# A change to a kernel

A Trainium2 kernel in Tile. Each change is traced through the code before it is run; then its result is given, and at the end why.

## The inputs

From the reference program:

~~~python
D_MODEL = 1024
BATCH = 1
SEQ = 512
DEPTH = 1
GDN_HEADS = 8
GDN_DK = 128
GDN_DV = 128
GDN_CONV = 4
GDN_CHUNK = 64
FOX_HEADS = 8
FOX_DH = 128
FOX_BLOCK = 128
D_FF = 4 * D_MODEL
EPS = 1e-6
GDN_QK_W = GDN_HEADS * GDN_DK
GDN_V_W = GDN_HEADS * GDN_DV
FOX_W = FOX_HEADS * FOX_DH
IN_SPLITS = (GDN_QK_W, GDN_QK_W, GDN_V_W, GDN_V_W, GDN_HEADS, GDN_HEADS,
             FOX_W, FOX_W, FOX_W, FOX_HEADS, D_MODEL, D_MODEL)
N_IN = sum(IN_SPLITS)
kernel_name = "hybrid_gdn_fox_gated_merge_block"
_drawn_inputs = setup_inputs
def setup_inputs(seed: int = 0) -> dict:
    key = jax.random.key(seed)
    ks = jax.random.split(key, 20)
    f32 = jnp.float32
    def nrm(k, shape, fan_in):
        return jax.random.normal(k, shape, f32) * (fan_in ** -0.5)
    def gain(k, shape):
        return 1.0 + 0.02 * jax.random.normal(k, shape, f32)
    dt = jnp.exp(jax.random.uniform(ks[5], (DEPTH, GDN_HEADS), f32,
                                    minval=float(np.log(1e-3)), maxval=float(np.log(1e-1))))
    return {
        "x": jax.random.normal(ks[0], (BATCH, SEQ, D_MODEL), f32),
        "norm_mix_g": gain(ks[1], (DEPTH, D_MODEL)),
        "w_in": nrm(ks[2], (DEPTH, D_MODEL, N_IN), D_MODEL),
        "gdn_conv_w": nrm(ks[3], (DEPTH, GDN_CONV, 2 * GDN_QK_W + GDN_V_W), GDN_CONV),
        "gdn_a_log": jnp.log(jax.random.uniform(ks[4], (DEPTH, GDN_HEADS), f32, minval=1.0, maxval=16.0)),
        "gdn_dt_bias": dt + jnp.log(-jnp.expm1(-dt)),
        "gdn_norm_g": gain(ks[6], (DEPTH, GDN_DV)),
        "fox_q_norm_g": gain(ks[7], (DEPTH, FOX_DH)),
        "fox_k_norm_g": gain(ks[8], (DEPTH, FOX_DH)),
        "fox_f_bias": jax.random.uniform(ks[9], (DEPTH, FOX_HEADS), f32, minval=2.0, maxval=6.0),
        "w_proj_gdn": nrm(ks[10], (DEPTH, GDN_V_W, D_MODEL), GDN_V_W),
        "w_proj_fox": nrm(ks[11], (DEPTH, FOX_W, D_MODEL), FOX_W),
        "w_out": nrm(ks[12], (DEPTH, D_MODEL, D_MODEL), D_MODEL),
        "norm_mlp_g": gain(ks[13], (DEPTH, D_MODEL)),
        "w_up": nrm(ks[14], (DEPTH, D_MODEL, D_FF), D_MODEL),
        "w_down": nrm(ks[15], (DEPTH, D_FF, D_MODEL), D_FF),
    }
def setup_inputs(seed=0):
    import zlib
    import numpy as np
    out = dict(_drawn_inputs(seed))
    spreads = {}
    factors = {'norm_mix_g': 4.378,
     'gdn_norm_g': 8.0,
     'fox_q_norm_g': 8.0,
     'fox_k_norm_g': 8.0,
     'norm_mlp_g': 12.158}
    for name, (base, spread) in spreads.items():
        noise = np.random.default_rng([zlib.crc32(name.encode()), seed]).standard_normal(out[name].shape)
        drawn = base * np.exp(spread * noise) if base else spread * noise
        out[name] = __import__('jax').numpy.asarray(drawn.astype(out[name].dtype))
    for name, factor in factors.items():
        out[name] = (out[name] * factor).astype(out[name].dtype)
    return out
~~~

## The kernel

This version passes the check below. Parts that the changes do not touch are left out, as marked.

~~~python
from contextlib import ExitStack
import concourse.bass as bass
import concourse.tile as tile
from concourse import mybir
from concourse.masks import (make_causal_mask, make_identity,
                             make_lower_triangular, make_upper_triangular)
F32 = mybir.dt.float32
F32R = mybir.dt.float32r
AF = mybir.ActivationFunctionType
ALU = mybir.AluOpType
AX = mybir.AxisListType
PSUM = bass.MemoryType.PSUM
DRAM = bass.MemoryType.DRAM
P = 128
T = 512
D = 1024
KT = D // P
H = 8
NCH = T // P
EPS = 1e-6
NPG = 50
NACC = 12
NMM = 3
NZX = 5
DC = 2
NWARM = 10
NZ1 = 5
LA_NEW = 6
LA_RAW = 3
LA_SPLIT = 2
INV_STEP = 2500
def hybrid_block(tc, a, out):
    nc = tc.nc
    ctx = ExitStack()
    cp = ctx.enter_context(tc.tile_pool(name="cp", bufs=1))
    pgp = ctx.enter_context(tc.tile_pool(name="pgp", bufs=NPG))
    wraw = ctx.enter_context(tc.tile_pool(name="wraw", bufs=3))
    whl = ctx.enter_context(tc.tile_pool(name="whl", bufs=4))
    smp = ctx.enter_context(tc.tile_pool(name="smp", bufs=8))
    drp = ctx.enter_context(tc.tile_pool(name="drp", bufs=1, space=DRAM))
    mix = ExitStack()
    cm = mix.enter_context(tc.tile_pool(name="cm", bufs=1))
    rwp = mix.enter_context(tc.tile_pool(name="rwp", bufs=3))
    atp = mix.enter_context(tc.tile_pool(name="atp", bufs=1))
    sbp = mix.enter_context(tc.tile_pool(name="sbp", bufs=1))
    fxp = mix.enter_context(tc.tile_pool(name="fxp", bufs=2))
    psx = ExitStack()
    pmm = psx.enter_context(tc.tile_pool(name="pmm", bufs=NMM, space=PSUM))
    pat = psx.enter_context(tc.tile_pool(name="pat", bufs=8 - NMM, space=PSUM))
    n_names = [0]
    def nm(s):
        n_names[0] += 1
        return f"{s}_{n_names[0]}"
    TAGS = {"junk": 2, "proj": 3}
    TAGS_OF = {"relu": "proj", "z": "proj", "sg": "proj", "sq": "junk"}
    FOX_TAGS = ("bias", "p", "pTs")
    def page(dt=F32, s="pg"):
        if s in FOX_TAGS:
            return fxp.tile([P, T], dt, tag=s, name=nm(s))
        tag = TAGS_OF.get(s, s)
        if tag in TAGS:
            return pgp.tile([P, T], dt, tag=tag, name=nm(s), bufs=TAGS[tag])
        return pgp.tile([P, T], dt, tag="pg", name=nm(s))
    KEEP = ("ones", "expo", "ident", "c_norm_mlp_g", "rs_h", "ss_h")
    def const(shape, s, dt=F32):
        return (cp if s in KEEP else cm).tile(shape, dt, tag=s, name=s)
    def small(n, s="sm"):
        return smp.tile([P, n], F32, tag="sm", name=nm(s))
    def mmps(s="mm"):
        return pmm.tile([P, T], F32, tag="mm", name=nm(s))
    def atps(s="at"):
        return pat.tile([P, T], F32, tag="at", name=nm(s))
    def v3(ap, n):
        return ap.rearrange("p (a b) -> p a b", a=n)
    def bc(ap, n):
        return ap.unsqueeze(2).to_broadcast(list(ap.shape) + [n])
    def cs(c):
        return slice(c * P, (c + 1) * P)
    mm = nc.tensor.matmul
    vec, act, pool = nc.vector, nc.scalar, nc.gpsimd
    def transposes(src, s):
        pt = atps(s)
        for c in range(NCH):
            nc.tensor.transpose(pt[:, cs(c)], src[:, cs(c)], ident)
        return pt
    tasks = []
    def tick():
        for t in list(tasks):
            try:
                next(t)
            except StopIteration:
                tasks.remove(t)
    def finish(*which):
        while any(t in tasks for t in which):
            tick()
    def start(gen):
        tasks.append(gen)
        return gen
    seq = [("w_ab", 0)] + [("w_z", i) for i in range(NZ1)]
    for g in range(2):
        if g:
            seq += [("w_z", i) for i in range(NZ1, H)]
        seq += [("w_gdn", g * 12 + i) for i in range(12)]
        seq += [("w_fox", g * 12 + i) for i in range(12)]
    seq += [("w_ga", i) for i in range(KT)] + [("w_pg", i) for i in range(KT)]
    for i in range(KT):
        seq += [("w_gb", i), ("w_pf", i)]
    NC, NSUB = 4, 2
    ORDER = {"w_o": ("P1", "P5", "P6", "P2", "P3", "P7", "P4"), "w_u": ("P1", "P2", "P5", "P6", "P3", "P7", "P4"),
             "w_d": ("P1", "P5", "P6", "P3", "P7", "P2", "P4")}
    FACTOR = {"P1": (0, None), "P2": (3, None), "P5": (1, "P1"), "P6": (2, "P5"), "P3": (2, None), "P7": (1, "P3"),
              "P4": (3, "P6")}
    def product_units(w, c):
        return [(p, (w, c, s_)) for p in ORDER[w] for s_ in range(NSUB)]
    seq += product_units("w_o", 0)
    for c in range(NC):
        seq += product_units("w_u", c) + product_units("w_d", c)
    raws, units = {}, []
    pos = [0]
    factors = {}
    fresh = [None, None]
    def load(n):
        nme, i = seq[n]
        if nme in FACTOR:
            w, c, s_ = i
            q, old = FACTOR[nme]
            if old is None:
                raw = fresh[s_].tile([P, D], F32, tag="raw", name=nm("draw"))
                nc.sync.dma_start(raw, a[w][c, q, s_])
            else:
                raw = factors[old, i]
                nc.gpsimd.dma_start(raw, a[w][c, q, s_], accum_op=ALU.add)
            factors[nme, i] = raw
            raws[n] = raw, [slice(0, D)]
            return
        w = 256 if nme == "w_ab" else D
        raw = wraw.tile([P, D], F32, tag="raw", name=nm("raw"))
        cuts = [slice(0, 512), slice(512, D)] if 0 < n < 3 else [slice(0, w)]
        for c in cuts:
            nc.sync.dma_start(raw[:, c], a[nme][i][:, c])
        raws[n] = raw, cuts
    def prefetch_raw(n):
        for m in range(pos[0], min(len(seq), n)):
            if m not in raws:
                load(m)
    def prefetch_new(n):
        for m in range(pos[0], min(len(seq), n)):
            if m not in raws and seq[m][0] in FACTOR and FACTOR[seq[m][0]][1] is None and fresh[0]:
                load(m)
    def prefetch_split(n):
        while len(units) < min(len(seq), n):
            raw, cuts = raws[len(units)]
            hi = whl.tile([P, D], F32R, tag="hi", name=nm("hi"))
            if not units:
                h3 = v3(hi[:, 0:512], KT)
                r3 = v3(raw[:, 0:256], KT)
                act.copy(h3[:, :, 0:32], r3)
                vec.tensor_tensor(h3[:, :, 32:64], r3, h3[:, :, 0:32].bitcast(F32), op=ALU.subtract)
                units.append((hi, None))
                continue
            lo = whl.tile([P, D], F32R, tag="lo", name=nm("lo"))
            for c in cuts:
                act.copy(hi[:, c], raw[:, c])
                vec.tensor_tensor(lo[:, c], raw[:, c], hi[:, c].bitcast(F32), op=ALU.subtract)
            units.append((hi, lo))
    def unit(nme):
        n = pos[0]
        assert seq[n][0] == nme, (seq[n], nme)
        pos[0] += 1
        prefetch_raw(n + 1 + LA_RAW)
        prefetch_new(n + 1 + LA_NEW)
        prefetch_split(n + 1 + LA_SPLIT)
        return units[n]
    def dense(nme, rhi, rlo, cols=P):
        hi, lo = unit(nme)
        ps = mmps()
        o = ps[:cols, :]
        for k in range(KT):
            w = hi[:, k * cols:(k + 1) * cols]
            mm(o, w, rhi(k), start=(k == 0), stop=False)
            mm(o, w, rlo(k), start=False, stop=False)
        tick()
        for k in range(KT):
            mm(o, lo[:, k * cols:(k + 1) * cols], rhi(k), start=False, stop=(k == KT - 1))
        return ps
    def split(src, scale=None, dst=None):
        hi, lo = dst or (page(F32R, "hi")[:, :], page(F32R, "lo")[:, :])
        if scale is None:
            act.copy(hi, src)
            vec.tensor_tensor(lo, src, hi.bitcast(F32), op=ALU.subtract)
        else:
            act.activation(hi, src, AF.Copy, scale=scale)
            vec.scalar_tensor_tensor(lo, src, scale, hi.bitcast(F32),
                                     op0=ALU.mult, op1=ALU.subtract)
        return hi, lo
    ones = const([P, P], "ones")
    vec.memset(ones, 1.0)
    warm = const([P, 1], "warm")
    act.copy(warm, ones[:, 0:1])
    expo = const([P, 16], "expo")
    vec.memset(expo, -0.5)
# ... lines 202 to 204 left out
    for _ in range(NWARM):
        mm(pw[:, 0:P], ones, ones, start=True, stop=True)
    def small_in(name, shape, eng=None):
        t = const(shape, "c_" + name)
        (eng or nc.sync).dma_start(t, a[name])
        return t
    def small_row(name, n):
        t = const([P, n], "c_" + name)
        nc.sync.dma_start(t, a[name].partition_broadcast(P))
        return t
    mix_g = small_in("norm_mix_g", [P, KT], nc.gpsimd)
    xt = [page(s="x") for _ in range(KT)]
    for k in range(KT):
        nc.sync.dma_start(xt[k], a["xT"][k])
        if k < 2:
# ... lines 220 to 227 left out
    fk_g = small_in("fox_k_norm_g", [P, 1])
    mlp_g = small_in("norm_mlp_g", [P, KT])
    upper = const([P, P], "upper")
    make_upper_triangular(nc, upper, diag=True)
# ... lines 232 to 238 left out
    for b in range(4):
        act.copy(blk_id[b * 32:(b + 1) * 32, :], ident[b * 32:(b + 1) * 32, b * 32:(b + 1) * 32])
    fqs = const([P, 1], "fqs")
    pool.tensor_scalar(fqs, fq_g, float(P) ** -0.5, None, op0=ALU.mult)
    def rsq(dst, src):
        pool.tensor_tensor(dst, src, expo[:, 0:src.shape[-1]], op=ALU.pow)
    def sumsq(sqs):
        pss = atps("ss")
        for c in range(NCH):
            mm(pss[:, c * 64:(c + 1) * 64], sqs[:, cs(c)], ones[:, 0:64], start=True, stop=True)
        return pss
    def inv_rms(pss, rs, rb):
        for c in range(NCH):
            vec.tensor_scalar(rs[:, c:c + 1], pss[:, c * 64:c * 64 + 1], 1.0 / D, EPS, op0=ALU.mult, op1=ALU.add)
        rsq(rs, rs)
        yield
        prb = atps("rb")
        for c in range(NCH):
            mm(prb[:, cs(c)], rs[:, c:c + 1].to_broadcast([P, P]), ident, start=True, stop=True)
        act.copy(rb, prb)
    uhi, ulo = [page(F32R, "uhi") for _ in range(KT)], [page(F32R, "ulo") for _ in range(KT)]
    rs = const([P, NCH], "rs")
    rb = const([P, T], "rb")
    def xh(k):
        return xs[k][0]
    def xl(k):
        return xs[k][1]
    def uh(k):
        return uhi[k][:, :]
    def ul(k):
        return ulo[k][:, :]
    xs = []
    early = [(atp, "AT", 4), (sbp, "sub", 2)]
    spots = []
    for pool_, tag, n in early:
        t = pool_.tile([P, n * T], F32R, tag=tag, name=nm("xs"))
        spots += [t[:, i * T:(i + 1) * T] for i in range(n)]
    sqs = page(s="proj")
    for k in range(KT):
        xs.append(split(xt[k], mix_g[:, k:k + 1], dst=spots[2 * k:2 * k + 2] if k < 3 else None))
        if k < 2:
            prefetch_split(2 + k)
        sq = page(s="sq") if k else sqs
        act.activation(sq, xt[k], AF.Square)
        if k:
            vec.tensor_tensor(sqs, sqs, sq, op=ALU.add)
    first = [unit("w_ab"), unit("w_z"), unit("w_z")]
    fps = [mmps() for _ in first]
    for k in range(KT):
        w = first[0][0][:, k * 64:(k + 1) * 64]
        mm(fps[0][:64, :], w, xh(k), start=(k == 0), stop=False)
        mm(fps[0][:64, :], w, xl(k), start=False, stop=(k == KT - 1))
        for (hi, lo), o in zip(first[1:], fps[1:]):
            mm(o, hi[:, cs(k)], xh(k), start=(k == 0), stop=False)
            mm(o, hi[:, cs(k)], xl(k), start=False, stop=False)
            mm(o, lo[:, cs(k)], xh(k), start=False, stop=(k == KT - 1))
    pss = sumsq(sqs)
    def normalise():
        for k in range(KT):
            pool.tensor_tensor(xt[k], xt[k], rb, op=ALU.mult)
            split(xt[k], mix_g[:, k:k + 1], dst=(uh(k), ul(k)))
            if k % 2:
                yield
# ... lines 302 to 309 left out
    rowd = drp.tile([3, NCH, H, P], F32, tag="rowd", name="rowd")
    def rowc(t):
        return t[:, :].unsqueeze(1).to_broadcast([P, NCH, H])
    def gates(ps):
        abT = page(s="abT")
        act.copy(abT[:64, :], ps[:64, :])
        yield from inv_rms(pss, rs, rb)
        start(normalise())
# ... lines 318 to 330 left out
        ee = const([P, NCH, 16], "ee")
        vec.scalar_tensor_tensor(ee, yy, -1.0, yy, op0=ALU.mult, op1=ALU.min)
        act.activation(ee, ee, AF.Exp)
        yield
        vec.tensor_scalar(beta, beta, 1.0, None, op0=ALU.add)
        vec.reciprocal(beta, beta)
        zz = const([P, NCH, 16], "zz")
        vec.tensor_scalar(zz, ee, 2.0, None, op0=ALU.add)
        vec.reciprocal(zz, zz)
        vec.tensor_tensor(zz, zz, ee, op=ALU.mult)
        vec.tensor_tensor(ee, zz, zz, op=ALU.mult)
# ... lines 342 to 345 left out
        vec.scalar_tensor_tensor(pp, pp, 1.0, zz, op0=ALU.add, op1=ALU.mult)
        vec.tensor_scalar(yy, yy, 0.0, None, op0=ALU.max)
        vec.scalar_tensor_tensor(gf, pp, 2.0, yy, op0=ALU.mult, op1=ALU.add)
        vec.scalar_tensor_tensor(gf[:, :, 0:8], gf[:, :, 0:8], -1.0, rowc(aexp), op0=ALU.mult, op1=ALU.mult)
        vec.tensor_scalar(gf[:, :, 8:16], gf[:, :, 8:16], -1.0, None, op0=ALU.mult)
        act.copy(ghi, gf[:, :, 0:8])
        vec.tensor_tensor(glo, gf[:, :, 0:8], ghi[:, :, :].bitcast(F32), op=ALU.subtract)
        yield
        pc = atps("cum")
# ... lines 355 to 375 left out
        nc.sync.dma_start(rowd[:, :, :, :].rearrange("k c h t -> (k c h) t"), rowsT)
        vec.tensor_tensor(kds, tot[:, :, 0:8], cum[:, :, 0:8], op=ALU.subtract)
        act.activation(kds, kds, AF.Exp)
        act.activation(dec, tot[:, :, 0:8], AF.Exp)
        vec.scalar_tensor_tensor(nbe, beta, -1.0, rows[:, 0], op0=ALU.mult, op1=ALU.mult)
    def row_tile(src, v=None):
        t = rwp.tile([P, T], F32, tag="row", name=nm("row"))
        nc.sync.dma_start(v3(t[:, :], NCH) if v else t, src)
        return t
    def row_page(kind, h):
        return row_tile(rowd[kind, :, h, :].partition_broadcast(P), True)
    G = 4
    NI = G * NCH
    B = 32
    ssqa = const([P, NCH, H], "ssqa")
    omd = drp.tile([H, P, T], F32, tag="omd", name="omd")
    obd = drp.tile([H, P, T], F32, tag="obd", name="obd")
    def uppers(shape=(P, NCH, P)):
        return upper[:, :].unsqueeze(1).to_broadcast(list(shape))
    def decays(g, box, after=None):
        while after is not None and after in tasks:
            yield
        hs = range(g * G, g * G + G)
# ... lines 399 to 417 left out
        for h in hs:
            br = row_page(1, h)
            eb = page(s="eb")
            pool.tensor_tensor(eb, box[h][0], br, op=ALU.mult)
            box[h].append(eb)
            yield
    def project(h, j):
        ps = dense("w_gdn", uh, ul)
        cw = convw[:, h * 3 + j, :]
        y = page(s="conv")
        act.activation(y, ps, AF.Copy, scale=cw[:, 3:4])
        for i in (2, 1, 0):
            s = 3 - i
            vec.scalar_tensor_tensor(y[:, s:], ps[:, :T - s], cw[:, i:i + 1], y[:, s:],
                                     op0=ALU.mult, op1=ALU.add)
        act.activation(y, y, AF.Silu)
        return y
    def head(h, AT, q, k, v, box, res):
        pk = transposes(k, "ktm")
        junk = page(s="junk")
# ... lines 438 to 454 left out
        kT = page(s="kT")
        act.copy(kT, pk2)
        yield
        while len(box.get(h, ())) < 2:
            yield
        em, eb = box[h]
# ... lines 461 to 472 left out
        vec.tensor_tensor(am, pkq, em, op=ALU.mult)
        pool.tensor_tensor(q, q, er, op=ALU.mult)
        res[hi_] = (kT, q, kn, vb, am)
    HB = B // 2
    x_id = const([P, B * HB], "x_id")
    def invert(AT):
        bl = [slice(b * B, (b + 1) * B) for b in range(4)]
        dg = page(s="dg")
        for b in range(4):
            act.copy(v3(dg[bl[b], :], NI), AT[bl[b], :, bl[b]])
        yield
        E_ = sbp.tile([P, B * B], F32, tag="sub", name=nm("E"))
        vec.transpose(E_[:, :].rearrange("p (c d i) -> p c d i", c=B, d=2),
                      dg[:, :].rearrange("p (i c) -> p c i", i=NI).unsqueeze(2).to_broadcast([P, B, 2, NI]))
        X_ = page(s="X")
# ... lines 488 to 492 left out
        for j in range(B - 1):
            r, n = B - 1 - j, j // 2 + 1
            tmp = smp.tile([P, 144], F32, tag="tmp", name=nm("tmp"), bufs=2)
            t3 = tmp[:, 0:r * n].rearrange("p (a b) -> p a b", a=r)
            vec.tensor_tensor(t3, E3[:, j + 1:, j:j + 1].to_broadcast([P, r, n]),
                              X3[:, j:j + 1, 0:n].to_broadcast([P, r, n]), op=ALU.mult)
            vec.tensor_tensor(X3[:, j + 1:, 0:n], X3[:, j + 1:, 0:n], t3, op=ALU.subtract)
            w += 2 * (130 + r * n)
            if w > INV_STEP:
# ... lines 502 to 506 left out
        XT = page(s="XT")
# ... lines 508 to 510 left out
        X2 = sbp.tile([P, NI, 64], F32, tag="sub", name=nm("X2"))
        pool.memset(X2[0:32, :, 32:64], 0.0)
        act.copy(X2[0:32, :, 0:32], Xd3[0:32, :, :])
        act.copy(X2[32:64, :, 32:64], Xd3[32:64, :, :])
        yield
        qs = page(s="Q")
        for p in range(2):
            b0, b1 = bl[2 * p], bl[2 * p + 1]
            pq = atps("Qp")
            for i in range(NI):
                mm(pq[b1, i * B:(i + 1) * B], AT[b0, i, b1], Xd3[b0, i, :], start=True, stop=True)
            (vec.tensor_copy if p else act.copy)(qs[b1, :], pq[b1, :])
        for b in range(4):
            act.copy(AT[bl[b], :, bl[b]], XT3[bl[b], :, :])
        yield
        for p in range(2):
            b0, b1 = bl[2 * p], bl[2 * p + 1]
            pq = atps("Tp")
            for i in range(NI):
                mm(pq[b0, i * B:(i + 1) * B], qs[b1, i * B:(i + 1) * B], XT3[b1, i, :], start=True, stop=True)
            act.mul(AT[b0, :, b1], v3(pq[b0, :], NI), -1.0)
        pq = atps("Tq")
        for i in range(NI):
            mm(pq[bl[1], i * B:(i + 1) * B], XT3[bl[1], i, :], qs[bl[1], i * B:(i + 1) * B], start=True, stop=True)
        vec.tensor_scalar(X2[bl[1], :, 0:32], v3(pq[bl[1], :], NI), -1.0, None, op0=ALU.mult)
        yield
# ... lines 537 to 552 left out
    def scan(g, AT, hd):
        st = None
        for c in range(NCH):
# ... lines 556 to 568 left out
            vn = page(s="vn")
            act.copy(vn, pv)
            yield
            if c < NCH - 1:
# ... lines 573 to 576 left out
                if c == 0:
                    vec.tensor_copy(sn, pS)
                else:
                    for i in range(G):
                        vec.scalar_tensor_tensor(sn[:, cs(i)], st[:, cs(i)], dec[:, c, g * G + i:g * G + i + 1],
# ... lines 582 to 587 left out
            om = page(s="om")
            act.copy(om, po)
            junk = page(s="junk")
            act.activation(junk, om, AF.Square)
# ... lines 592 to 602 left out
    def group_chain(g, AT, hd, heads):
        while any(t in tasks for t in heads):
            yield
        yield from invert(AT)
        yield from scan(g, AT, hd)
    def gdn_group(g, box):
        AT = atp.tile([P, NI, P], F32, tag="AT", name=nm("AT"))
        hd = [None] * G
        hts = []
        for i in range(G):
            h = g * G + i
            ys = []
            for j in range(3):
                ys.append(project(h, j))
                tick()
            hts.append(start(head(h, AT, *ys, box, hd)))
        return start(group_chain(g, AT, hd, hts))
    fq = []
    hold = [False]
    def fox_worker():
        done = 0
        while done < H:
            if done >= len(fq):
                yield
                continue
            if hold[0]:
                yield
                continue
            h, qk, vt = fq[done]
            done += 1
            sq = small(16, "fss")
            for half in range(2):
# ... lines 635 to 656 left out
            yield
            while not vt:
                yield
            po = None
            st = {}
            for step in range(NCH + 2):
# ... lines 663 to 681 left out
                if 0 <= i < NCH:
# ... lines 683 to 689 left out
                    pTs = page(s="pTs")
                    act.copy(pTs[:, :n], pT[:, :n])
                    st[i] = pTs
                i = step - 2
                if 0 <= i < NCH:
                    if po is None:
                        po = atps("fo")
                    for c in range(i + 1):
                        mm(po[:, cs(i)], vt[0][:, cs(c)], st[i][:, cs(c)], start=(c == 0), stop=(c == i))
                yield
            o = page(s="ob")
            act.copy(o, po)
            nc.sync.dma_start(obd[h], o)
    def fox_pair(hp):
        vts = ([], [])
        for pn in range(3):
            us = [unit("w_fox"), unit("w_fox")]
            pg2 = [page(s="fqk"), page(s="fqk")]
            for t2 in range(2):
                ps = mmps("fx")
                for tb in (2 * t2, 2 * t2 + 1):
                    o = ps[:, (tb % 2) * 256:(tb % 2 + 1) * 256]
                    for k in range(KT):
                        w = us[k // 4][0][:, (k % 4) * 256:(k % 4 + 1) * 256]
                        mm(o, uhi[k][:, cs(tb)], w, start=(k == 0), stop=False)
                        mm(o, ulo[k][:, cs(tb)], w, start=False, stop=False)
                    for k in range(KT):
                        mm(o, uhi[k][:, cs(tb)], us[k // 4][1][:, (k % 4) * 256:(k % 4 + 1) * 256], start=False,
                           stop=(k == KT - 1))
                    if tb % 2 == 0:
                        tick()
                if pn < 2:
                    act.copy(pg2[t2], ps)
                else:
                    for j in range(2):
                        (vec.tensor_copy if j else act.copy)(
                            v3(pg2[j][:, 2 * t2 * P:(2 * t2 + 2) * P], 2), v3(ps[:, :], 2)[:, :, cs(j)])
                tick()
            if pn < 2:
                fq.append((2 * hp + pn, pg2, vts[pn]))
            else:
                vts[0].append(pg2[0])
                vts[1].append(pg2[1])
    gt = start(gates(fps[0]))
    tick()
    tick()
    zd = drp.tile([H, P, T], F32, tag="zd", name="zd")
    def zgate(h):
        if h < 2:
            ps = fps[1 + h]
        elif h < NZX:
            ps = dense("w_z", xh, xl)
        else:
            ps = dense("w_z", uh, ul)
        z = page(s="proj")
        if h < NZX:
            vec.tensor_tensor(z, ps, rb, op=ALU.mult)
            ps = z
        act.activation(z, ps, AF.Silu)
        nc.sync.dma_start(zd[h], z)
        tick()
    for h in range(NZ1):
        zgate(h)
    box = {}
    start(decays(0, box, gt))
    fw = start(fox_worker())
    ch0 = gdn_group(0, box)
    fox_pair(0)
    fox_pair(1)
    start(decays(1, box, ch0))
    for h in range(NZ1, H):
        zgate(h)
    hold[0] = True
    ch1 = gdn_group(1, box)
    hold[0] = False
    fox_pair(2)
    fox_pair(3)
    def lst(ts_, j):
        return lambda k: ts_[k][j]
    oa, sga = [], []
    def gate_gdn():
        zs = []
        for h in range(H):
            z = page(s="z")
            nc.sync.dma_start(z, zd[h])
            zs.append(z)
            if h % 4 == 3:
                yield
        for h in range(H):
            while h >= G and ch1 in tasks:
                yield
            om = row_tile(omd[h])
            yield
            pt = transposes(om, "omT")
            vec.scalar_tensor_tensor(zs[h], pt, gdn_g, zs[h], op0=ALU.mult, op1=ALU.mult)
            oa.append(split(zs[h]))
            yield
    gg = start(gate_gdn())
    for h in range(H):
        ps = dense("w_ga", uh, ul)
        sg = page(s="sga")
        act.copy(sg, ps)
        sga.append(sg)
        tick()
    finish(gg)
    ma = []
    finish(fw)
    for n in range(KT):
        act.activation(sga[n], sga[n], AF.Sigmoid)
    for n in range(KT):
        ps = dense("w_pg", lst(oa, 0), lst(oa, 1))
        vec.tensor_tensor(sga[n], ps, sga[n], op=ALU.mult)
        ma.append(sga[n])
        tick()
    obs = [split(row_tile(obd[h])) for h in range(H)]
    mix.close()
    fresh[:] = [wraw, ctx.enter_context(tc.tile_pool(name="draw", bufs=3))]
    accp = ctx.enter_context(tc.tile_pool(name="accp", bufs=NACC))
    def accpage(s):
        return accp.tile([P, T], F32, tag="acc", name=nm(s))
    def quarters(s):
        return [{(i, j): page(s=s) for j in range(2) for i in range(2)} for _ in range(NSUB)]
    def of_half(pg_, f):
        return pg_[:, f * 256:(f + 1) * 256]
    merged = quarters("m")
    for n in range(KT):
        s_, j, f = n // 4, n // 2 % 2, n % 2
        ps = dense("w_gb", uh, ul)
        sg = page(s="sg")
        act.activation(sg, ps, AF.Sigmoid)
        ps = dense("w_pf", lst(obs, 0), lst(obs, 1))
        vec.tensor_tensor(sg, ps, sg, op=ALU.mult)
        for i in range(2):
            pool.tensor_tensor(of_half(merged[s_][i, j], f), of_half(sg, i), of_half(ma[n], i), op=ALU.add)
    psx.close()
    pat = ctx.enter_context(tc.tile_pool(name="pall", bufs=8, space=PSUM))
    BANKS = {"P1": ("U", True), "P2": ("W", True), "P5": ("V", True), "P6": ("U", False), "P3": ("V", False),
             "P7": ("U", False), "P4": ("U", False)}
    accs = [[accpage("acc") for _ in range(2)] for _ in range(NCH)]
    for tb in range(NCH):
        for l in range(2):
            nc.sync.dma_start(accs[tb][l], a["x"][tb][:, l * T:(l + 1) * T])
    def act_forms(w, qs, res):
        s1 = [None] * NSUB
        for p in ORDER[w]:
            for s_ in range(NSUB):
                q = qs[s_]
                x = {"P1": (0, 0), "P2": (0, 1), "P4": (1, 1)}.get(p)
                if x is not None:
                    x = q[x]
                elif p == "P7":
                    x = q[1, 0]
                    vec.tensor_tensor(x, q[0, 0], x, op=ALU.subtract)
                else:
                    if p == "P5":
                        s1[s_] = accpage("s")
                    x = s1[s_]
                    if p == "P5":
                        vec.tensor_tensor(x, q[1, 0], q[1, 1], op=ALU.subtract)
                    elif p == "P6":
                        vec.tensor_tensor(x, x, q[0, 0], op=ALU.subtract)
                    else:
                        vec.tensor_tensor(x, q[0, 1], x, op=ALU.add)
                hi, lo = page(F32R, "shi"), page(F32R, "slo")
                act.copy(hi, x)
                vec.tensor_tensor(lo, x, hi[:, :].bitcast(F32), op=ALU.subtract)
                res[p, s_] = hi, lo
            yield
    def tokens_product(w, c, gen, forms, done):
        chains, left = {}, {(0, 0): 2, (0, 1): 2, (1, 1): 2, (1, 0): 2 if w == "w_o" else 1}
        def add(i, l, ps, op):
            for t in range(2):
                acc = accs[2 * i + t][l]
                vec.tensor_tensor(acc, acc, ps[t], op=op)
            left[i, l] -= 1
            if not left[i, l]:
                done(i, l)
        for n, p in enumerate(ORDER[w]):
            while len(forms) < NSUB * min(n + 3, len(ORDER[w])):
                next(gen, None)
            b, first = BANKS[p]
            if w == "w_o" and p == "P4":
                b, first = "X", True
            if first:
                chains[b] = [atps("down"), atps("down")]
            ps = chains[b]
            for s_ in range(NSUB):
                whi, wlo = unit(p)
                shi, slo = forms[p, s_]
                for f in range(2):
                    wh, wl = whi[:, f * T:(f + 1) * T], wlo[:, f * T:(f + 1) * T]
                    for t in range(2):
                        k = slice(f * 256 + t * P, f * 256 + (t + 1) * P)
                        last = s_ == NSUB - 1 and f == 1
                        mm(ps[t], shi[:, k], wh, start=first and s_ == 0 and f == 0, stop=False, skip_group_check=True)
                        mm(ps[t], slo[:, k], wh, start=False, stop=False, skip_group_check=True)
                        mm(ps[t], shi[:, k], wl, start=False, stop=last, skip_group_check=True)
                tick()
            if p in ("P1", "P2"):
                add(0, 0, ps, ALU.add)
            elif p == "P5":
                add(1, 1, ps, ALU.add)
            elif p == "P6":
                add(0, 1, ps, ALU.subtract)
            elif p == "P3":
                add(0, 1, ps, ALU.add)
            elif p == "P7":
                if w == "w_o":
                    add(1, 0, ps, ALU.add)
                add(1, 1, ps, ALU.subtract)
            else:
                add(1, 0, ps, ALU.add)
    hq = quarters("hq")
    hforms = {}
    hgen = act_forms("w_u", hq, hforms)
    rs_h = const([P, NCH], "rs_h")
    ss_h = const([P, NCH, 2], "ss_h")
    def normalise_h(i):
        sl = slice(2 * i, 2 * i + 2)
        for t in range(2):
            for l in range(2):
                junk = page(s="junk")
                act.activation(junk, accs[2 * i + t][l], AF.Square, accum_out=ss_h[:, 2 * i + t, l:l + 1])
        vec.tensor_tensor(rs_h[:, sl], ss_h[:, sl, 0], ss_h[:, sl, 1], op=ALU.add)
        vec.tensor_scalar(rs_h[:, sl], rs_h[:, sl], 1.0 / D, EPS, op0=ALU.mult, op1=ALU.add)
        rsq(rs_h[:, sl], rs_h[:, sl])
        yield
        for l in range(2):
            hn = []
            for t in range(2):
                x = page(s="proj")
                vec.tensor_scalar(x, accs[2 * i + t][l], rs_h[:, 2 * i + t:2 * i + t + 1], None, op0=ALU.mult)
                hn.append(x)
            yield
            for j in range(2):
                pt = atps("hnT")
                for f in range(2):
                    for t in range(2):
                        nc.tensor.transpose(pt[:, f * 256 + t * P:f * 256 + (t + 1) * P], hn[t][:, cs(2 * j + f)], ident)
                for f in range(2):
                    n = 4 * l + 2 * j + f
                    act.activation(of_half(hq[l][i, j], f), of_half(pt, f), AF.Copy, scale=mlp_g[:, n:n + 1])
            yield
        for _ in range(2 if i == 0 else 5):
            next(hgen)
            yield
    ready = [2, 2]
    def h_done(i, l):
        ready[i] -= 1
    def normalise():
        for i in range(2):
            while ready[i]:
                yield
            yield from normalise_h(i)
    ht = start(normalise())
    mforms = {}
    tokens_product("w_o", 0, act_forms("w_o", merged, mforms), mforms, h_done)
    while len(hforms) < 2 * NSUB:
        tick()
    def mlp_up(c):
        qs, chains, forms = quarters("act"), {}, {}
        gen = act_forms("w_d", qs, forms)
        def square(x):
            act.activation(x, x, AF.Square)
        for p in ORDER["w_u"]:
            b, first = BANKS[p]
            if first:
                chains[b] = [atps("up"), atps("up")]
            if p == "P5":
                finish(ht)
                if not forms:
                    next(gen)
            for s_ in range(NSUB):
                whi, wlo = unit(p)
                ps = chains[b][s_]
                for f in range(2):
                    o = of_half(ps, f)
                    for part, wx in ((0, whi), (1, whi), (0, wlo)):
                        for kb in range(4):
                            mm(o, wx[:, (2 * kb + f) * P:(2 * kb + f + 1) * P], of_half(hforms[p, kb // 2][part], kb % 2),
                               start=first and f == 0 and part == 0 and wx is whi and kb == 0, stop=wx is wlo and kb == 3,
                               skip_group_check=True)
                tick()
                q = qs[s_]
                if p == "P1":
                    act.copy(q[0, 0], ps)
                    continue
                elif p == "P2":
                    x = q[0, 0]
                    vec.tensor_tensor(x, x, ps, op=ALU.add)
                elif p == "P5":
                    act.copy(q[1, 1], ps)
                    continue
                elif p == "P6":
                    act.mul(q[0, 1], ps, -1.0)
                    continue
                elif p == "P3":
                    x = q[0, 1]
                    vec.tensor_tensor(x, x, ps, op=ALU.add)
                elif p == "P7":
                    x = q[1, 1]
                    vec.tensor_tensor(x, x, ps, op=ALU.subtract)
                elif p == "P4":
                    x = q[1, 0]
                    act.activation(x, ps, AF.Relu)
                    square(x)
                    continue
                act.activation(x, x, AF.Relu)
                square(x)
        return gen, forms
    def give(i, l):
        for tb in (2 * i, 2 * i + 1):
            nc.sync.dma_start(out[tb][:, l * T:(l + 1) * T], accs[tb][l])
    for c in range(NC):
        tokens_product("w_d", c, *mlp_up(c), give if c == NC - 1 else lambda i, l: None)
    assert not tasks and pos[0] == len(seq)
    ctx.close()
def _layout(inputs):
    import numpy as np
    f = {k: np.asarray(v) for k, v in inputs.items()}
    c = np.ascontiguousarray
    def units(w):
        n = w.shape[1] // P
        return c(w.reshape(KT, P, n, P).transpose(2, 1, 0, 3).reshape(n, P, D))
    w = f["w_in"][0]
    o = {}
    x = f["x"][0]
    o["xT"] = c(x.T.reshape(KT, P, T))
    ab = np.zeros((D, 32), w.dtype)
    ab[:, 0:16] = w[:, 4096:4112]
    ab[:, 16:24] = w[:, 7184:7192]
    o["w_ab"] = c(ab.reshape(KT, P, 32).transpose(1, 0, 2).reshape(1, P, KT * 32))
    qkv = w[:, 0:3072].reshape(D, 3, H, P).transpose(0, 2, 1, 3).reshape(D, 3072)
    o["w_gdn"] = units(qkv)
    o["conv"] = c(f["gdn_conv_w"][0].reshape(4, 3, H, P).transpose(3, 2, 1, 0).reshape(P, 24, 4))
    fx = w[:, 4112:7184].reshape(D, 3, H // 2, 2, P)
    pan = []
    for hp in range(H // 2):
        for j in range(2):
            pan.append(np.concatenate([fx[:, 0, hp, j], fx[:, 1, hp, j]], axis=1))
        pan.append(np.concatenate([fx[:, 2, hp, 0], fx[:, 2, hp, 1]], axis=1))
    pan = np.stack(pan)
    o["w_fox"] = c(pan.reshape(12, 2, 4, P, 256).transpose(0, 1, 3, 2, 4).reshape(24, P, D))
    o["w_z"] = units(w[:, 3072:4096])
    o["w_ga"] = units(w[:, 7192:8216])
    o["w_gb"] = units(w[:, 8216:9240])
    o["w_pg"] = units(f["w_proj_gdn"][0])
    o["w_pf"] = units(f["w_proj_fox"][0])
    quarters = ((0, 0), (0, 1), (1, 1), (1, 0))
    def tokens_quarters(w):
        n = w.shape[0] // D
        wq = w.reshape(n, 2, 2, 2, P, 2, T)
        return c(np.stack([wq[:, :, j, :, :, l] for j, l in quarters], 1).transpose(0, 1, 2, 4, 3, 5)
                 .reshape(n, 4, 2, P, D))
    o["w_o"] = tokens_quarters(f["w_out"][0])
    o["w_d"] = tokens_quarters(f["w_down"][0])
    wq = f["w_up"][0].reshape(2, 2, 2, P, 4, 2, 2, 2, P)
    o["w_u"] = c(np.stack([wq[:, j, :, :, :, :, l] for j, l in quarters], 0)
                 .transpose(4, 0, 5, 3, 1, 2, 6, 7).reshape(4, 4, 2, P, D))
    o["x"] = c(x.reshape(NCH, P, D))
    o["norm_mix_g"] = c(f["norm_mix_g"][0].reshape(KT, P).T)
    o["norm_mlp_g"] = c(f["norm_mlp_g"][0].reshape(KT, P).T)
    o["gdn_a_log"] = c(f["gdn_a_log"][0])
    o["gdn_dt_bias"] = c(f["gdn_dt_bias"][0])
    o["fox_f_bias"] = c(f["fox_f_bias"][0])
    for n in ("gdn_norm_g", "fox_q_norm_g", "fox_k_norm_g"):
        o[n] = c(f[n][0].reshape(P, 1))
    return o
def kernel(**inputs):
    import numpy as np
    import concourse.bacc as _bacc
    from concourse.bass_utils import run_bass_kernel_spmd as _run
    arrays = _layout(inputs)
    nc = _bacc.Bacc("TRN2", target_bir_lowering=False, num_devices=1)
    aps = {n: nc.dram_tensor(n, v.shape, mybir.dt.from_np(v.dtype), kind="ExternalInput").ap()
           for n, v in arrays.items()}
    out = nc.dram_tensor("out", (NCH, P, D), F32, kind="ExternalOutput").ap()
# ... lines 1067 to 1071 left out
~~~

## The check

Each version is built for the chip and then run in the instruction-level simulator with its race detector on. The run must end, and the outputs must be finite and agree with the reference within bounds. A version can fail by a data race, a semaphore race, a deadlock, NaN or inf, wrong values, a read of memory that it has not written, or a refusal by the build. The simulator fills memory that was never written with NaN and refuses most reads of bytes that still belong to an earlier tile. Tile gives a tile its slot at its first write; tiles of one tag take their slots in the order in which the code first writes them, while other ready work may be reordered; a deadlock over slots is found when the kernel is built. The race detector takes semaphore waits and drains, with what follows from them, as order. Queue order serves between TensorE's matmuls and transposes, except in the row-tile case below; on another engine it does not order a compute instruction's write after an earlier compute instruction's read, whatever the distance. It also counts as data races, when nothing orders them, two engines on one PSUM bank and 32-partition quadrant, reads included; two matmuls from different row tiles of one tiling mode into one bank and quadrant; and two Pool instructions in which different Q7 cores both read or both write the same 16 partitions, the cores being counted from each operand's start partition. A wait on an engine's compute instruction covers its earlier compute instructions. Most reads of SBUF or PSUM bytes last written under another tensor's name are refused, padding included.

## Change 1, to the kernel above

~~~diff
--- before.py
+++ after.py
@@ -18,7 +18,7 @@
 H = 8
 NCH = T // P
 EPS = 1e-6
-NPG = 50
+NPG = 52
 NACC = 12
 NMM = 3
 NZX = 5
@@ -103,8 +103,7 @@
         seq += [("w_gdn", g * 12 + i) for i in range(12)]
         seq += [("w_fox", g * 12 + i) for i in range(12)]
     seq += [("w_ga", i) for i in range(KT)] + [("w_pg", i) for i in range(KT)]
-    for i in range(KT):
-        seq += [("w_gb", i), ("w_pf", i)]
+    seq += [("w_gb", i) for i in range(KT)] + [("w_pf", i) for i in range(KT)]
     NC, NSUB = 4, 2
     ORDER = {"w_o": ("P1", "P5", "P6", "P2", "P3", "P7", "P4"), "w_u": ("P1", "P2", "P5", "P6", "P3", "P7", "P4"),
              "w_d": ("P1", "P5", "P6", "P3", "P7", "P2", "P4")}
@@ -802,6 +801,7 @@
         ma.append(sga[n])
         tick()
     obs = [split(row_tile(obd[h])) for h in range(H)]
+    mg = []
     mix.close()
     fresh[:] = [wraw, ctx.enter_context(tc.tile_pool(name="draw", bufs=3))]
     accp = ctx.enter_context(tc.tile_pool(name="accp", bufs=NACC))
@@ -811,16 +811,51 @@
         return [{(i, j): page(s=s) for j in range(2) for i in range(2)} for _ in range(NSUB)]
     def of_half(pg_, f):
         return pg_[:, f * 256:(f + 1) * 256]
+    def act_forms(w, q, res, s_):
+        for p in ORDER[w]:
+            x = {"P1": (0, 0), "P2": (0, 1), "P4": (1, 1)}.get(p)
+            if x is not None:
+                x = q[x]
+            elif p == "P7":
+                x = q[1, 0]
+                vec.tensor_tensor(x, q[0, 0], x, op=ALU.subtract)
+            elif p == "P5":
+                x = s1 = accpage("s")
+                vec.tensor_tensor(x, q[1, 0], q[1, 1], op=ALU.subtract)
+            elif p == "P6":
+                x = s1
+                vec.tensor_tensor(x, x, q[0, 0], op=ALU.subtract)
+            else:
+                x = s1
+                vec.tensor_tensor(x, q[0, 1], x, op=ALU.add)
+            hi, lo = page(F32R, "shi"), page(F32R, "slo")
+            act.copy(hi, x)
+            vec.tensor_tensor(lo, x, hi[:, :].bitcast(F32), op=ALU.subtract)
+            res[p, s_] = hi, lo
+            yield
+    def make(forms, gens, *products):
+        for p in products:
+            for s_ in range(NSUB):
+                while (p, s_) not in forms:
+                    next(gens[s_])
     merged = quarters("m")
+    mforms = {}
+    mgens = [act_forms("w_o", merged[s_], mforms, s_) for s_ in range(NSUB)]
     for n in range(KT):
-        s_, j, f = n // 4, n // 2 % 2, n % 2
         ps = dense("w_gb", uh, ul)
         sg = page(s="sg")
         act.activation(sg, ps, AF.Sigmoid)
+        mg.append(sg)
+        tick()
+    for n in range(KT):
+        s_, j, f = n // 4, n // 2 % 2, n % 2
         ps = dense("w_pf", lst(obs, 0), lst(obs, 1))
+        sg = mg[n]
         vec.tensor_tensor(sg, ps, sg, op=ALU.mult)
         for i in range(2):
             pool.tensor_tensor(of_half(merged[s_][i, j], f), of_half(sg, i), of_half(ma[n], i), op=ALU.add)
+        for _ in range(2 if n >= 4 else 0):
+            next(mgens[0], None)
     psx.close()
     pat = ctx.enter_context(tc.tile_pool(name="pall", bufs=8, space=PSUM))
     BANKS = {"P1": ("U", True), "P2": ("W", True), "P5": ("V", True), "P6": ("U", False), "P3": ("V", False),
@@ -829,33 +864,7 @@
     for tb in range(NCH):
         for l in range(2):
             nc.sync.dma_start(accs[tb][l], a["x"][tb][:, l * T:(l + 1) * T])
-    def act_forms(w, qs, res):
-        s1 = [None] * NSUB
-        for p in ORDER[w]:
-            for s_ in range(NSUB):
-                q = qs[s_]
-                x = {"P1": (0, 0), "P2": (0, 1), "P4": (1, 1)}.get(p)
-                if x is not None:
-                    x = q[x]
-                elif p == "P7":
-                    x = q[1, 0]
-                    vec.tensor_tensor(x, q[0, 0], x, op=ALU.subtract)
-                else:
-                    if p == "P5":
-                        s1[s_] = accpage("s")
-                    x = s1[s_]
-                    if p == "P5":
-                        vec.tensor_tensor(x, q[1, 0], q[1, 1], op=ALU.subtract)
-                    elif p == "P6":
-                        vec.tensor_tensor(x, x, q[0, 0], op=ALU.subtract)
-                    else:
-                        vec.tensor_tensor(x, q[0, 1], x, op=ALU.add)
-                hi, lo = page(F32R, "shi"), page(F32R, "slo")
-                act.copy(hi, x)
-                vec.tensor_tensor(lo, x, hi[:, :].bitcast(F32), op=ALU.subtract)
-                res[p, s_] = hi, lo
-            yield
-    def tokens_product(w, c, gen, forms, done):
+    def tokens_product(w, c, gens, forms, done):
         chains, left = {}, {(0, 0): 2, (0, 1): 2, (1, 1): 2, (1, 0): 2 if w == "w_o" else 1}
         def add(i, l, ps, op):
             for t in range(2):
@@ -865,8 +874,7 @@
             if not left[i, l]:
                 done(i, l)
         for n, p in enumerate(ORDER[w]):
-            while len(forms) < NSUB * min(n + 3, len(ORDER[w])):
-                next(gen, None)
+            make(forms, gens, *ORDER[w][:n + 3])
             b, first = BANKS[p]
             if w == "w_o" and p == "P4":
                 b, first = "X", True
@@ -901,7 +909,7 @@
                 add(1, 0, ps, ALU.add)
     hq = quarters("hq")
     hforms = {}
-    hgen = act_forms("w_u", hq, hforms)
+    hgens = [act_forms("w_u", hq[s_], hforms, s_) for s_ in range(NSUB)]
     rs_h = const([P, NCH], "rs_h")
     ss_h = const([P, NCH, 2], "ss_h")
     def normalise_h(i):
@@ -930,8 +938,8 @@
                     n = 4 * l + 2 * j + f
                     act.activation(of_half(hq[l][i, j], f), of_half(pt, f), AF.Copy, scale=mlp_g[:, n:n + 1])
             yield
-        for _ in range(2 if i == 0 else 5):
-            next(hgen)
+        for p in ORDER["w_u"][:2] if i == 0 else ORDER["w_u"][2:]:
+            make(hforms, hgens, p)
             yield
     ready = [2, 2]
     def h_done(i, l):
@@ -942,13 +950,12 @@
                 yield
             yield from normalise_h(i)
     ht = start(normalise())
-    mforms = {}
-    tokens_product("w_o", 0, act_forms("w_o", merged, mforms), mforms, h_done)
+    tokens_product("w_o", 0, mgens, mforms, h_done)
     while len(hforms) < 2 * NSUB:
         tick()
     def mlp_up(c):
         qs, chains, forms = quarters("act"), {}, {}
-        gen = act_forms("w_d", qs, forms)
+        gens = [act_forms("w_d", qs[s_], forms, s_) for s_ in range(NSUB)]
         def square(x):
             act.activation(x, x, AF.Square)
         for p in ORDER["w_u"]:
@@ -957,8 +964,7 @@
                 chains[b] = [atps("up"), atps("up")]
             if p == "P5":
                 finish(ht)
-                if not forms:
-                    next(gen)
+                make(forms, gens, "P1")
             for s_ in range(NSUB):
                 whi, wlo = unit(p)
                 ps = chains[b][s_]
@@ -996,7 +1002,7 @@
                     continue
                 act.activation(x, x, AF.Relu)
                 square(x)
-        return gen, forms
+        return gens, forms
     def give(i, l):
         for tb in (2 * i, 2 * i + 1):
             nc.sync.dma_start(out[tb][:, l * T:(l + 1) * T], accs[tb][l])
~~~

### Trace

1. The hunks, in order.
 - `NPG = 52`: the `pg` tag of `pgp` gains two `[P, T]` F32 slots, 4096 bytes per partition.
 - `seq`: units go from alternating `w_gb`/`w_pf` to eight `w_gb`, then eight `w_pf`. This touches the `wraw` and `whl` order.
 - `mg = []`: a Python list.
 - New `act_forms(w, q, res, s_)` for one half, and `make`. These touch tags `acc` and `pg`.
 - The merge loop is cut in two: eight `sg` tiles are kept in `mg`, then eight `w_pf` products read them. In trips 4 to 7 `mgens[0]` is stepped twice. This touches tags `mm`, `proj`, `pg` and `acc`.
 - The old `act_forms` is removed.
 - `tokens_product`, `hgens`, `normalise_h`, `mlp_up` and its return are converted to generator lists.

2. `NPG`. The printed pools before `mix.close()` give, in KiB, `pgp` 52*2 + 2*2 + 3*2 = 114, `wraw` 12, `whl` two tags at 4*4 = 32, `rwp` 6, `atp` 8, `sbp` 4 and `fxp` 3*2*2 = 12: 188 together. `cm` and `cp` are partly in left-out lines, so the total cannot be formed against the roughly 208 KiB usable. After `mix.close()` the `draw` pool (12) and `accp` (24) replace 30 KiB plus `cm`, giving 194 plus `cp` and `smp`. No overflow can be shown from the printed lines.

3. Unit order. `unit` asserts `seq[n][0] == nme`. The new code calls `dense("w_gb", ...)` eight times, then `dense("w_pf", ...)` eight times, and `seq` now lists exactly that. Index i equals n in both loops, and the next unit is `w_o` P1, asked for by `tokens_product`. The names match on every trip.

4. Generator arithmetic. For `w_o` the order is P1, P5, P6, P2, P3, P7, P4.
 - P5 sets `s1` = q10 - q11; P6 subtracts q00; P3 adds it to q01; P7 overwrites q10 with q00 - q10 after P5 has read it. These are the same formulas as in the removed block.
 - `s1` is assigned in P5 before P6 or P3 reads it, in both `w_u` and `w_d` order too.
 - In the merge loop the generator of half 0 starts at n=4, when n=0..3 have written both halves of all four pages of `merged[0]` (s_ = n//4 = 0). Trip 4 yields P1 and P5, trip 5 P6 and P2, trip 6 P3 and P7, trip 7 P4 and then a finish caught by `None`.
 - `mgens[1]` is first stepped by `make` in `tokens_product`, after n=7. No form reads an unwritten page.

5. `acc` slots. Half 0 takes one `s` at n=4, `accs` take eight, and half 1 takes one `s`: ten of twelve. The two `hgens` then take two more, making twelve, before any must be reused. Later pairs for `w_d` take slots freed after their P3 reads. No wait cycle appears here.

6. `normalise_h` and `mlp_up`. For i=0 `make` produces P1 and P2 for both halves, reading only `hq[..][0, 0]` and `[0, 1]`, both written by the i=0 pass. `while len(hforms) < 2 * NSUB` then ends at four. For i=1 the remaining five products follow. `make(forms, gens, "P1")` at P5 reads q00, which was finished when P2 was squared. `make(forms, gens, *ORDER[w][:n + 3])` asks for the same first n+3 products as the old count. These conversions hold.

7. The split loop: which slots hold `mg`? `page(s="sg")` goes through `TAGS_OF = {..., "sg": "proj", ...}` and then `TAGS = {"junk": 2, "proj": 3}`, so every `sg` has tag `proj` with `bufs=3`. The diff leaves both lines alone. Raising `NPG` adds slots to tag `pg`, not to `proj`. Eight `sg` tiles must therefore pass through three slots while each lives until its `w_pf` trip.
 - Before the change, `sg` n was written, multiplied and read by Pool within trip n, so one slot was freed per trip.
 - After it, `mg[0]` is last read by `pool.tensor_tensor(of_half(merged[s_][i, j], f), of_half(sg, i), ...)` in trip 0 of the second loop.

8. Does that alone block? In `gate_gdn` eight `z` tiles also go through `proj`'s three slots before being consumed, and that code passes. There z 3 waits for the release of z 0, whose consumers need only `row_tile(omd[0])`, `atps` and `split` pages. Those tags do not depend on z 3, so they can be scheduled ahead of it. Three slots for eight tiles is therefore not by itself a cycle; the path from `sg` 0's consumer back to `sg` 3 has to be followed.

9. That path, with the PSUM tag `mm` of `NMM = 3` slots:
 - `w_gb` 0, 1, 2: `ps` takes the three `mm` slots. Sigmoid writes `sg` 0, 1, 2 into the three `proj` slots and the `mm` slots are freed.
 - `w_gb` 3, 4, 5: `ps` takes the three `mm` slots. `act.activation(sg, ps, AF.Sigmoid)` of trip 3 is the first write of `sg` 3 and needs a `proj` slot. All three are held by `sg` 0, 1, 2. Trips 4 and 5 stand behind it in the tag.
 - `w_gb` 6: its `ps` needs an `mm` slot, but `ps` 3, 4 and 5 are each still to be read by their own Sigmoid.
 - `sg` 0 is released only after `vec.tensor_tensor(sg, ps, sg, op=ALU.mult)` and the two Pool adds of trip 0 in the second loop. Those need the `ps` of `w_pf` 0, also from `mmps()`, tag `mm`. Its first write comes after those of `w_gb` 6 and 7, because tiles of one tag are first written in code order.

10. The cycle is closed: `sg` 3 waits for `sg` 0's release, that waits for `w_pf` 0's bank, that stands behind `w_gb` 6's bank, and that waits for the Sigmoid of trip 3, which is the write of `sg` 3. Can reordering step around it? Pulling `w_pf` 0 ahead would break the order of tag `mm`. The `hi`/`lo` tiles in `whl` are in the new unit order as well, so `w_pf` 0's weights come after `w_gb` 7's. `tick()` adds no consumer of `mg`. No other line reads or releases `sg` 0 to 2.

11. Is any fault met sooner? Pool memory cannot be shown to overflow (step 2), and the operands of the new instructions are the same kinds as before: Vector reads one PSUM input with one SBUF input, and Pool touches SBUF only. Code left out lies before this loop and does not alter `TAGS_OF`, `TAGS` or `NMM` as printed. The generator rewrite is sound, but the split merge loop needs more live `proj` tiles than three slots plus three banks can carry: six `w_gb` products get banks and the seventh cannot. This holds on every schedule, so the forecast is a slot deadlock found when the kernel is built.

Verdict before the run: it deadlocks (chance of passing: 3 in 100).

### Result

The version deadlocked.

~~~text
DeadlockException: Deadlock detected!
Tile draw_1230_6688 (needed by I-6689, InstDMACopy from kernel.py::128) is waiting for a slot of tag 'raw' of pool 'draw' (bufs=3); all of that tag's slots are held by draw_1138_6252, draw_1198_6518, draw_1208_6563.
Tile sg_1103_6012 (needed by I-6013, InstActivation from kernel.py::847) is waiting for a slot of tag 'proj' of pool 'pgp' (bufs=3); all of that tag's slots are held by sg_1088_5913, sg_1093_5946, sg_1098_5979.
Tile hi_1125_6148 (needed by I-6150, InstTensorCopy from kernel.py::162) is waiting for a slot of tag 'hi' of pool 'whl' (bufs=4); all of that tag's slots are held by hi_1105_6016, hi_1110_6049, hi_1115_6082, hi_1120_6115.
Tile mm_1117_6086 (needed by I-6087, InstMatmult from kernel.py::179) is waiting for a slot of tag 'mm' of pool 'pmm' (bufs=3); all of that tag's slots are held by mm_1102_5987, mm_1107_6020, mm_1112_6053.
Tile raw_1132_6214 (needed by I-6215, InstDMACopy from kernel.py::139) is waiting for a slot of tag 'raw' of pool 'wraw' (bufs=3); all of that tag's slots are held by raw_1119_6113, raw_1124_6146, raw_1128_6180.
If the tiles on a line above must be live at the same time, raise bufs= for their tag or give some of them another tag.
  line 1073, in kernel: with tile.TileContext(nc, schedule_with_timeline_sim=True) as tc:
~~~

## Trying a fix

Steps 7 to 10 found it: `sg_1103` waits on `proj` (bufs=3), held by `sg_1088`, `sg_1093`, `sg_1098`; `mm_1117` waits behind it. The kept gates need eight slots together. Tag `pg` has the room; widening `proj` would cost 10 KiB more.

~~~diff
--- before.py
+++ after.py
@@ -844,5 +844,5 @@
     for n in range(KT):
         ps = dense("w_gb", uh, ul)
-        sg = page(s="sg")
+        sg = page(s="mg")
         act.activation(sg, ps, AF.Sigmoid)
         mg.append(sg)
~~~

The name `mg` falls to tag `pg`, so every Sigmoid can free its bank. Live there: 16 `uhi`/`ulo`, 8 `ma`, 16 `obs`, 8 gates, 48 of 52; `merged` uses the spare four and slots freed after `w_gb` 7. Half 0's 14 form pages come once gates and `ma` pages drain, about 40 at the last trip. Later forms keep their old order. The pool total, partly left out, remains a small risk. Chance of passing: 88 in 100.

The patched version passed the check.

The run confirms that moving the gates to tag `pg` cures the fault; the patched version was not run on a chip. Nothing is undone and no explicit order is added; the gates now take their turn for slots in tag `pg`, and page headroom is given up. "The kept gates need eight slots together" is false: six in `proj` would open this cycle, since `w_gb` 6 and 7 can hold two banks while `w_pf` 0 takes the third. The extra `NPG` slots were not tested alone.

## Why change 1 failed

The rule that decides the case comes from the check's text: tiles of one tag are first written in the order in which the code writes them, so no schedule may bring a `w_pf` bank forward past a waiting `w_gb` bank.

On a chip. The build stops while the instructions are being ordered, so no program exists and nothing reaches a chip.

The trace in hindsight. Step 7 found the tag, and steps 9 and 10 closed the cycle that the message shows.

Step 11 is false at "Code left out lies before this loop": the last omitted lines are in `kernel`, after it. Nothing rested on them.

Step 10's remark on `whl` order is true but was no link. Each trip splits the unit two ahead, so the weights of `w_pf` 0 and 1 already held slots there.

The result settles the doubt of step 8, whether three slots for eight tiles block here. The space total that step 2 left open is settled by the patched version, which passed with `NPG` at 52.

To carry over. When a loop is split so that a tile outlives its trip, look up the tag its name really maps to and its `bufs`. Then check whether the consumer needs another tag's slot that stands behind the blocked writer.
